# A change to a kernel

A Trainium2 kernel in raw Bass. Each change is traced through the code before it is run; then its result is given, and at the end why.

## The inputs

From the reference program:

~~~python
D_MODEL = 1024
BATCH = 1
SEQ = 512
DEPTH = 1
N_MIXERS = 2
POOL_EXPAND = 2
D_POOL = POOL_EXPAND * D_MODEL
POOL_WINDOWS = (2, 4, 8, 16)
N_POOL_GROUPS = len(POOL_WINDOWS)
POOL_GROUP = D_POOL // N_POOL_GROUPS
HEAD_DIM = 64
N_HEADS = D_MODEL // HEAD_DIM
N_KV = 4
HPG = N_HEADS // N_KV
D_ATT = N_HEADS * HEAD_DIM
D_KV = N_KV * HEAD_DIM
N_BRANCH = 3
CMP_BLOCK = 32
CMP_STRIDE = 16
CMP_HIDDEN = 4 * HEAD_DIM
SEL_BLOCK = 64
SEL_TOPN = 8
WINDOW = 256
Q_BLOCK = 64
NSA_SPLITS = (D_ATT, D_KV, D_KV, D_KV, D_KV, D_KV, D_KV, D_ATT, N_BRANCH * N_HEADS)
NSA_VALUE_SLOTS = (2, 4, 6)
D_NSA_IN = sum(NSA_SPLITS)
N_POOL_LAYERS = (DEPTH + N_MIXERS - 1) // N_MIXERS
N_NSA_LAYERS = DEPTH // N_MIXERS
DN_ALPHA = (2.0 * DEPTH) ** 0.25
DN_BETA = (8.0 * DEPTH) ** -0.25
LN_EPS = 1e-5
NEG_INF = -1e30
FORCE_SCORE = 1e9
CHUNK = 64
MIX_WIDTH = D_MODEL
CONV_W = MIX_WIDTH // 2
LRU_W = MIX_WIDTH - CONV_W
N_CONV_HEADS = 8
N_LRU_HEADS = 8
CONV_HD = CONV_W // N_CONV_HEADS
def setup_inputs(seed=0):
    out = dict(first_inputs(seed))
    for name, value in second_inputs(seed + 1).items():
        if name != "x":
            out[name + "_2"] = value
    return out
def setup_inputs(seed=0):
    import zlib
    import numpy as np
    out = dict(_drawn_inputs(seed))
    spreads = {}
    factors = {'pool_scale': 8.0,
     'norm1_g_2': 5.534,
     'conv_b_b_2': 3.409,
     'b_r_2': 21.672,
     'b_i_2': 8.0,
     'gn_a_2': 52.439,
     'gn_b_2': 59.463,
     'norm2_g_2': 25.721,
     'final_g_2': 25.55}
    for name, (base, spread) in spreads.items():
        noise = np.random.default_rng([zlib.crc32(name.encode()), seed]).standard_normal(out[name].shape)
        drawn = base * np.exp(spread * noise) if base else spread * noise
        out[name] = __import__('jax').numpy.asarray(drawn.astype(out[name].dtype))
    for name, factor in factors.items():
        out[name] = (out[name] * factor).astype(out[name].dtype)
    return out
~~~

## The kernel

This version passes the check below. Parts that the changes do not touch are left out, as marked.

~~~python
import concourse.bass as bass
from concourse import mybir
from contextlib import ExitStack
P = 128
T = 512
NT = T // P
DM = 1024
KD = DM // P
WINDOWS = (2, 4, 8, 16)
NG = len(WINDOWS)
GC = 4
PAD = 16
NKP = NG * GC
ADA_W = 512
ADA_K = KD // 2
PAIRS = (2, 3, 3, 2)
PAIR0 = (0, 2, 5, 8, 10)
NPAIR = 12
ADA_RING = 2
ADA_ACC = 3
WSLOTS = 4
NIN = NG * 8
NWO = 16
NRES = 6
NSEQ = NIN + NWO - NRES
FIRST2 = NIN + NWO
NJ = 4
XR, GR, GCT, XA, GB = range(5)
HEADS = 8
TOPK = 16
NKEYS = 128
DKH = 64
RING = 8
EARLY = 3
STEPS = NT * HEADS
BATCH = 2
LN_EPS = 1e-5
EPS = 1e-6
ALPHA = 2.0 ** 0.25
LOWEST = -3.0e38
C_C, C_SCALE = 0, 8
C_CONVA, C_CONVB = 24, 36
C_CBB, C_BR, C_BI, C_LAM, C_GNA, C_GNB, NPAR = 52, 56, 60, 64, 68, 72, 76
def mixers_and_peer(nc, x, xT, par, ln_g, ln_b, w_in, w_grp, w_out, w_ada, b_ada, norm1, w_in2,
                    w_r, w_i, w_out2, norm2, w_q, keysT, experts, final_g, out):
    f32, u32, f32r = mybir.dt.float32, mybir.dt.uint32, mybir.dt.float32r
    ALU, ACT, AX = mybir.AluOpType, mybir.ActivationFunctionType, mybir.AxisListType
    with ExitStack() as ctx:
        def sb(name, shape, dt=f32):
            return ctx.enter_context(nc.sbuf_tensor(name, shape, dt))
        def sem(name):
            return ctx.enter_context(nc.semaphore(name))
        XRES = (nc.sbuf_base + 31) // 32 * 32
        xres = sb("xres", [P, NT, DM])
        ada = sb("ada", [P, 6, DM])
        LNW = (nc.sbuf_base + 31) // 32 * 32
        lnw = sb("lnw", [P, 2, DM])
        ident = sb("ident", [P, P])
# ... lines 59 to 63 left out
        stats = sb("stats", [P, 17])
# ... lines 65 to 67 left out
        KB = 256
        ARENA = (nc.sbuf_base + 31) // 32 * 32
        arena = sb("arena", [P, 156 * KB])
        def view(kb, n):
            at = int(kb * KB)
            return arena[:, at:at + n]
        def parts(name, kb, slots, n):
            t = nc.alloc_sbuf_tensor_at(name, [P, slots, 2, n], f32r, offset=ARENA + int(kb * 1024))
            return t
# ... lines 77 to 108 left out
        xtmp = view(128, DM)
        junk2 = view(151, DM)
        wq = view(0, KD * DM).rearrange("p (k f) -> p k f", k=KD)
        ring = view(32, RING * 2 * DM).rearrange("p (r f) -> p r f", r=RING)
        outb = view(96, DM)
        diag = view(100, RING * P).rearrange("p (r f) -> p r f", r=RING)
        h2 = view(108, (NT + 1) * DM).rearrange("p (t f) -> p t f", t=NT + 1)
        cur = view(132, 2 * NKEYS).rearrange("p (c n) -> p c n", c=2)
        cand = view(133, TOPK * TOPK).rearrange("p (a b) -> p a b", a=TOPK)
        hot = view(134, TOPK * 2 * TOPK).rearrange("p (k c a) -> p k c a", k=TOPK, c=2)
        rest = view(136, 2 * NKEYS)
        gate, dots, acts = (view(137 + 0.125 * i, 2 * TOPK).rearrange("p (e n) -> p e n", e=2) for i in range(3))
        idxf = view(137.5, TOPK)
        keys = view(144, HEADS * NKEYS).rearrange("p (h n) -> p h n", h=HEADS)
        h2T = lnw[:, 0, :].rearrange("p (k f) -> p k f", k=KD)
        qT = ada[:, 0, 0:2 * P].rearrange("p (a t) -> p a t", a=2)
        h2next = ada[:, 1, :]
        h2cur = ada[:, 2, :]
        fing = ada[:, 3, :]
        def hl_of(n):
            if NSEQ <= n < FIRST2:
                i = n - NSEQ
                return wres_hl[:, i, :, :] if i < 4 else wres2_hl[:, i - 4, :, :]
            r = n % WSLOTS
            if r < WSLOTS - 1:
                return w_hl[:, r, :, :]
            return w_hl_lnw[:, :, :] if n < NSEQ else w_hl_top[:, :, :]
# ... lines 136 to 149 left out
        def mm_count(n):
            return n + 1 if n < NSEQ else n + 1 - NRES
        def ada_bank(p):
            if p >= PAIR0[NG]:
                return ps[6 + p - PAIR0[NG]]
            g = max(g for g in range(NG) if PAIR0[g] <= p)
            return ps[4 + p - PAIR0[g]]
# ... lines 157 to 159 left out
        best = sb("best", [P, TOPK])
# ... lines 161 to 165 left out
        esum = sb("esum", [P, 1])
        idx = sb("idx", [P, 2, TOPK], u32)
        ps = [ctx.enter_context(nc.psum_tensor(f"ps{i}", [P, T], f32)) for i in range(8)]
# ... lines 169 to 180 left out
        bd_in, keys_in, wout2_in, wq_in, fing_in = map(sem, ("bd_in", "keys_in", "wout2_in", "wq_in", "fing_in"))
        consts = sem("consts")
        vconsts = sem("vconsts")
# ... lines 184 to 202 left out
        cx_ready, yb_ready, ya_ready, yT_ready = map(sem, ("cx_ready", "yb_ready", "ya_ready", "yT_ready"))
        v_ready = sem("v_ready")
        tanh_ready = sem("tanh_ready")
        om_ready, om_root = sem("om_ready"), sem("om_root")
        var_ready, row_ready, root_ready = sem("var_ready"), sem("row_ready"), sem("root_ready")
        rn_ready = sem("rn_ready")
        h2n_ready = sem("h2n_ready")
        y2_mm, y2_read, h2_ready, h2_tr, h2T_ready = map(
            sem, ("y2_mm", "y2_read", "h2_ready", "h2_tr", "h2T_ready"))
        q_mm, q_copied, score_mm, score_ready = map(sem, ("q_mm", "q_copied", "score_mm", "score_ready"))
        arr = [sem(f"arr{r}") for r in range(RING)]
        slot_free = sem("slot_free")
        pool_go = sem("pool_go")
        vec_go = sem("vec_go")
        best_ready, exp_ready, idx_ready = map(sem, ("best_ready", "exp_ready", "idx_ready"))
        dots_done, gelu_done, diag_ready = map(sem, ("dots_done", "gelu_done", "diag_ready"))
        tile_mm, tile_read = sem("tile_mm"), sem("tile_read")
        out_ready, out_stored, outb_free = sem("out_ready"), sem("out_stored"), sem("outb_free")
        block = ctx.enter_context(nc.Block())
        def row_on_all(row):
            return row.rearrange("(a n) -> a n", a=1).to_broadcast([P, DM])
        @block.sync
        def _(sp):
            def load_chunk(n):
                if n < NSEQ:
                    if n >= WSLOTS:
                        sp.wait_ge(w_mm, n - WSLOTS + 1)
                elif n >= FIRST2 + WSLOTS:
                    sp.wait_ge(w_mm, mm_count(n - WSLOTS))
                if n < NIN:
                    src = w_in[n // 8, n % 8, :, :]
                elif n < FIRST2:
                    src = w_out[n - NIN, :, :]
                else:
                    src = w_in2[(n - FIRST2) // 5, (n - FIRST2) % 5, :, :]
                sp.dma_start(raw_of(n), src).then_inc(raw_arrival(n)[0], 16)
            for k in range(0, KD, 2):
                sp.dma_start(xT_s[:, k:k + 2, :], xT[k * P:(k + 2) * P, :].rearrange("(k p) t -> p k t", p=P)).then_inc(xT_in[k // 2], 16)
                if k == 0:
                    load_chunk(0)
                    sp.dma_start(pars[:, :], par).then_inc(par_in, 16)
            for n in range(1, NIN + 6):
                load_chunk(n)
            sp.wait_ge(yin_ready, NKP)
            for n in range(NSEQ, NSEQ + 4):
                load_chunk(n)
            load_chunk(NIN + 6)
            sp.wait_ge(grp_mm, NKP)
            for t in range(NT):
                sp.dma_start(xres[:, t, :], x[t * P:(t + 1) * P, :]).then_inc(x_in, 16)
            for n in range(NIN + 7, NSEQ):
                load_chunk(n)
            sp.wait_ge(ada_acc, 2 * NPAIR)
            for n in range(NSEQ + 4, FIRST2):
                load_chunk(n)
            sp.wait_ge(w_mm, 40)
            sp.dma_start(lnw[:, 0, :], row_on_all(ln_g)).then_inc(ln_in, 16)
            sp.dma_start(lnw[:, 1, :], row_on_all(ln_b)).then_inc(ln_in, 16)
            sp.wait_ge(w_mm, NSEQ)
            for n in range(FIRST2, FIRST2 + WSLOTS - 1):
                load_chunk(n)
            sp.wait_ge(yout_mm, NT)
            load_chunk(FIRST2 + WSLOTS - 1)
            sp.wait_ge(bd_zero, 2)
            for e in range(2):
                r = slice(64 * e, 64 * e + 64)
                sp.dma_start(bdr[r, :, r], w_r[e, :, :, :]).then_inc(bd_in, 16)
                sp.dma_start(bdi[r, :, r], w_i[e, :, :, :]).then_inc(bd_in, 16)
            sp.dma_start(keys.rearrange("p h n -> p (h n)"), keysT).then_inc(keys_in, 16)
            for n in range(FIRST2 + WSLOTS, FIRST2 + 5 * NJ):
                load_chunk(n)
                if n == FIRST2 + 6:
                    sp.wait_ge(h1_tr, NT)
                    sp.dma_start(wout2.rearrange("p k f -> p (k f)"), w_out2).then_inc(wout2_in, 16)
            sp.wait_ge(w_mm, mm_count(FIRST2 + 5 * NJ - 1))
            sp.dma_start(wq.rearrange("p k f -> p (k f)"), w_q).then_inc(wq_in, 16)
            sp.wait_ge(h2_ready, NT)
            sp.dma_start(fing, row_on_all(final_g)).then_inc(fing_in, 16)
            with sp.Fori(0, NT, 1) as t:
                for half in range(2):
                    sp.wait_ge(out_ready, 2 * t + half + 1)
                    c = slice(half * T, (half + 1) * T)
                    sp.dma_start(out[bass.ds(t * P, P), c], outb[:, c]).then_inc(out_stored, 16)
                sp.wait_ge(out_stored, 32 * t + 32)
                sp.sem_inc(outb_free, 1)
        @block.gpsimd
        def _(pool):
            nc.gpsimd.memset(ident[:, :], 0.0).then_inc(consts, 1)
            nc.gpsimd.memset(ones[:, :], 1.0).then_inc(consts, 1)
            nc.gpsimd.iota(iota16[:, :], pattern=[[1, TOPK]], base=0, channel_multiplier=0,
                           allow_small_or_imprecise_dtypes=True).then_inc(consts, 1)
            nc.gpsimd.iota(invcnt[:, :], pattern=[[1, PAD]], base=1, channel_multiplier=0,
                           allow_small_or_imprecise_dtypes=True).then_inc(consts, 1)
            pool.wait_ge(consts, 4)
            nc.gpsimd.affine_select(out=ident[:, :], in_=ident[:, :], compare_op=ALU.not_equal, fill=1.0,
                                    base=0, pattern=[[-1, P]], channel_multiplier=1).then_inc(consts, 1)
            def load_ada(b):
                if b >= ADA_RING:
                    pool.wait_ge(ada_acc, b - ADA_RING + 1)
                pool.dma_start(adaring[:, b % ADA_RING, :, :].rearrange("p k f -> p (k f)"),
                               w_ada[b, :, :]).then_inc(ada_arr[b % ADA_RING], 16)
            def load_grp(g):
                if g:
                    pool.wait_ge(grp_mm, GC * g)
                pool.dma_start(wgrp.rearrange("p c d -> p (c d)"), w_grp[g, :, :]).then_inc(grp_arr, 16)
            pool.wait_ge(x_hi, KD)
            load_ada(0)
            load_ada(1)
            load_grp(0)
            for n in range(6):
                pool.dma_start(ada[:, n, :], row_on_all(b_ada[n * DM:(n + 1) * DM])).then_inc(bada_in, 16)
            pool.dma_start(ntmp, row_on_all(norm1)).then_inc(ntmp_in, 16)
            for b in range(ADA_RING, 2 * NPAIR):
                load_ada(b)
                for g in range(1, NG):
                    if b == 2 * PAIR0[g] + 1:
                        load_grp(g)
                if b == 2 * PAIR0[2] + 3:
                    pool.wait_ge(ada_added, 4)
                    pool.dma_start(ntmp, row_on_all(norm2)).then_inc(ntmp_in, 16)
            pool.wait_ge(yout_mm, NT)
            nc.gpsimd.memset(bdr, 0.0).then_inc(bd_zero, 1)
            nc.gpsimd.memset(bdi, 0.0).then_inc(bd_zero, 1)
            pool.wait_ge(w_mm, mm_count(FIRST2 + 5 * NJ - 1))
            with pool.Fori(0, STEPS // 2, 1) as i:
                for e in range(2):
                    pool.wait_ge(idx_ready, 2 * i + e + 1)
                    pool.sem_inc(pool_go, 1)
                    for n in range(TOPK):
                        pool.wait_ge(slot_free, 2 * TOPK * i + TOPK * e + n + 1)
                        pool.sem_inc(pool_go, 1)
                        nc.gpsimd.indirect_dma_start(
                            ring[:, n % RING, :], None, experts,
                            bass.IndirectOffsetOnAxis(ap=idx[:, e, n:n + 1], axis=0)).then_inc(arr[n % RING], 16)
        @block.tensor
        def _(pe):
            mm = nc.tensor.matmul
            def split_mm(dst, lhs, rhs, first, final):
                mm(dst, lhsT=lhs[0], rhs=rhs[0], start=first, stop=False)
                mm(dst, lhsT=lhs[0], rhs=rhs[1], start=False, stop=False)
                return mm(dst, lhsT=lhs[1], rhs=rhs[0], start=False, stop=final)
            def chunk_mm(dst, w, x_hl, tok=slice(0, T), x_ready=None):
                for k in range(KD):
                    if x_ready is not None:
# ... lines 347 to 352 left out
            pe.wait_ge(consts, 5)
            pe.wait_ge(vconsts, 1)
            def sum_ada(p):
                pe.wait_ge(ada_acc, 2 * p + 2)
                mm(ada_bank(p)[:, :], lhsT=ones[:, :], rhs=adaacc[:, p % ADA_ACC, :], start=True,
                   stop=True).then_inc(acc_mm, 1)
            for g in range(NG):
                for s in range(2 * GC):
# ... lines 361 to 471 left out
            def transpose_h2(src, bank):
                for k in range(KD):
                    last = nc.tensor.transpose(ps[bank + k // 4][:, (k % 4) * P:(k % 4 + 1) * P],
                                               src[:, k * P:(k + 1) * P], ident[:, :])
                last.then_inc(h2_tr, 1)
            def query(h, bank):
                for k in range(KD):
                    last = mm(ps[bank][:, 0:P], lhsT=wq[:, k, (h % HEADS) * P:(h % HEADS + 1) * P],
                              rhs=h2T[:, k, :], start=(k == 0), stop=(k == KD - 1))
                last.then_inc(q_mm, 1)
            def score(h, bank):
                for c in range(2):
                    r = slice(DKH * c, DKH * c + DKH)
                    last = mm(ps[bank + c][:, 0:NKEYS], lhsT=qT[r, h % 2, :], rhs=keys[r, h % HEADS, :],
                              start=True, stop=True)
                last.then_inc(score_mm, 1)
            pe.wait_ge(h2_ready, 1)
            transpose_h2(h2[:, 0, :], 0)
            pe.wait_ge(wq_in, 16)
            pe.wait_ge(keys_in, 16)
            pe.wait_ge(h2T_ready, 2)
            query(0, 0)
            query(1, 1)
            pe.wait_ge(q_copied, 1)
            score(0, 6)
            pe.sem_inc(slot_free, EARLY)
            wout2_mm(2, 0, True)
            pe.wait_ge(q_copied, 2)
            pe.wait_ge(y2_read, 2)
            score(1, 2)
            wout2_mm(2, 0, False)
            wout2_mm(2, 1, True)
            wout2_mm(2, 1, False)
            pe.wait_ge(score_ready, 2)
            for half in range(2):
                for early in (True, False):
                    wout2_mm(3, half, early)
            pe.wait_ge(y2_mm, 2 * NT)
            pe.sem_inc(slot_free, RING - EARLY)
            pe.wait_ge(y2_read, NT)
            pe.sem_inc(tile_read, 2)
            pe.wait_ge(vconsts, 2)
            with pe.Fori(0, NT, 1) as t:
                pe.wait_ge(tile_read, 2 * t + 2)
                for e in range(HEADS):
                    h = e + 2
                    for n in range(TOPK):
                        pe.wait_ge(diag_ready, t * (HEADS * TOPK) + TOPK * e + n + 1)
                        for half in range(2):
                            last = mm(ps[half][:, :], lhsT=diag[:, n % RING, :],
                                      rhs=ring[:, n % RING, DM + half * T:DM + (half + 1) * T],
                                      start=(e == 0 and n == 0), stop=(e == HEADS - 1 and n == TOPK - 1))
                            if e == HEADS - 1 and n == TOPK - 1 and half == 0:
                                last.then_inc(tile_mm, 1)
                        last.then_inc(slot_free, 1)
                        if n == 1:
                            if h == HEADS:
                                pe.wait_ge(h2T_ready, 2 * t + 4)
                            query(h, 2 + h % 2)
                        if n == 5:
                            pe.wait_ge(q_copied, HEADS * t + h + 1)
                            pe.wait_ge(score_ready, 2 * HEADS * t + 2 * (h - 1))
                            score(h, 4 + 2 * (h % 2))
                        if n == 7 and h == HEADS - 1:
                            pe.wait_ge(h2n_ready, t + 1)
                            transpose_h2(h2next, 2)
        @block.scalar
        def _(act):
            def hi_part(n):
                act.wait_ge(*raw_arrival(n))
                nc.scalar.copy(hl_of(n)[:, 0, :], raw_of(n)).then_inc(hi_ready, 1)
            hi_part(0)
            for k in range(KD):
                act.wait_ge(xT_in[k // 2], 16)
                nc.scalar.copy(xT_hl[:, k, 0, :], xT_s[:, k, :]).then_inc(x_hi, 1)
            hi_part(1)
            act.wait_ge(par_in, 16)
            nc.scalar.activation(cact[:, :], pars[:, C_C:C_C + KD], ACT.Silu).then_inc(cact_ready, 1)
            act.wait_ge(vconsts, 1)
            def grp_hi_parts(g, *chunks):
                for c in chunks:
                    act.wait_ge(grp_arr, 16 * g + 16)
                    if g:
                        act.wait_ge(grp_mm, GC * g)
                    nc.scalar.copy(wgrp_hi[:, c, :], wgrp[:, c, :]).then_inc(grp_hi, 1)
                    act.wait_ge(m_ready, GC * g + c + 1)
                    nc.scalar.copy(pooled_hi[:, c, :], pooled[:, c, :]).then_inc(grp_hi, 1)
            for g in range(NG):
                for s in range(GC):
                    hi_part(8 * g + s + 2)
                    act.wait_ge(w_mm, 8 * g + s + 1)
                    if g:
                        act.wait_ge(m_ready, GC * (g - 1) + s + 1)
                    nc.scalar.copy(upad[:, s, PAD:], ps[s][:, :]).then_inc(u_ready, 1)
                    if g == 0 and s == 1:
                        act.wait_ge(lam_one, 1)
                        nc.scalar.activation(lscr[:, 0, :], lscr[:, 0, :], ACT.Exp, scale=-1.0).then_inc(lam_exp, 1)
                    if g == 0 and s == 2:
                        act.wait_ge(lam_one, 2)
# ... lines 571 to 581 left out
            def yin_hi_part(c):
                act.wait_ge(yin_ready, c + 1)
                nc.scalar.copy(yin_hi[:, c, :], yin[:, c, :]).then_inc(yin_hi_ready, 1)
# ... lines 585 to 591 left out
            def root_of_squares(row, junk, nth):
                act.wait_ge(row_ready, nth)
                nc.scalar.activation(junk, row, ACT.Square, accum_out=stats[:, 14:15])
                act.drain()
                nc.scalar.activation(stats[:, 14:15], stats[:, 14:15], ACT.Sqrt, scale=1.0 / DM,
                                     bias=stats[:, 15:16]).then_inc(root_ready, 1)
# ... lines 598 to 620 left out
            def next_hi(i):
                if i + 3 < 5 * NJ:
                    hi_part(FIRST2 + i + 3)
            for j in range(NJ):
# ... lines 625 to 641 left out
                nc.scalar.activation(rt[:, 0:T], rt[:, 0:T], ACT.Tanh,
                                     scale=lrate[:, j:j + 1]).then_inc(tanh_ready, 1)
                act.wait_ge(w_mm, NSEQ + 5 * j + GCT + 1)
                nc.scalar.copy(gcs[:, 0:T], ps[GCT][:, :]).then_inc(gc_copied, 1)
                next_hi(5 * j + GCT)
                next_hi(5 * j + XA)
# ... lines 648 to 659 left out
            head_root(2 * NJ - 1)
            def copy_h2T(nth, bank):
                act.wait_ge(h2_tr, nth)
                for b in range(2):
                    nc.scalar.copy(h2T[:, 4 * b:4 * b + 4, :],
                                   ps[bank + b][:, :].rearrange("p (k f) -> p k f", k=4)).then_inc(h2T_ready, 1)
            def copy_q(h, bank, nth):
                act.wait_ge(q_mm, nth)
                nc.scalar.copy(qT[:, h % 2, :], ps[bank][:, 0:P]).then_inc(q_copied, 1)
            def copy_score(bank, nth):
                act.wait_ge(score_mm, nth)
                for c in range(2):
                    nc.scalar.copy(cur[:, c, :], ps[bank + c][:, 0:NKEYS]).then_inc(score_ready, 1)
            root_of_squares(xres[:, 0, :], junk2, NT + 1)
            copy_h2T(1, 0)
# ... lines 675 to 677 left out
            copy_q(1, 1, 2)
            act.wait_ge(best_ready, 1)
            nc.scalar.activation(best[:, :], best[:, :], ACT.Exp, accum_out=esum[:, :]).then_inc(exp_ready, 1)
            act.wait_ge(idx_ready, 1)
            copy_score(2, 2)
            root_of_squares(xres[:, 2, :], junk2, NT + 3)
            root_of_squares(xres[:, 3, :], junk2, NT + 4)
            act.wait_ge(vconsts, 2)
            with act.Fori(0, NT, 1) as t:
                for e in range(HEADS):
                    step, h = t * HEADS + e, e + 2
                    for b in range(TOPK // BATCH):
                        act.wait_ge(dots_done, step * TOPK + BATCH * (b + 1))
                        nc.scalar.activation(acts[:, e % 2, BATCH * b:BATCH * (b + 1)],
                                             dots[:, e % 2, BATCH * b:BATCH * (b + 1)], ACT.Gelu).then_inc(gelu_done, 1)
                        if b == 1:
                            copy_q(h, 2 + h % 2, HEADS * t + h + 1)
                        if b == 2 and h == HEADS - 2:
                            act.wait_ge(h2_tr, t + 1)
                            nc.scalar.copy(h2next, h2[:, t + 1, :]).then_inc(h2n_ready, 1)
                        if b == 3:
                            act.wait_ge(best_ready, step + 2)
                            nc.scalar.activation(best[:, :], best[:, :], ACT.Exp,
                                                 accum_out=esum[:, :]).then_inc(exp_ready, 1)
                            act.wait_ge(idx_ready, step + 2)
                            copy_score(4 + 2 * (h % 2), HEADS * t + h + 1)
                        if b == 5 and h == HEADS - 1:
                            copy_h2T(t + 2, 2)
                root_of_squares(outb, junk2, 2 * NT + 1 + t)
        @block.vector
        def _(dve):
            tt, ts, stt = nc.vector.tensor_tensor, nc.vector.tensor_scalar, nc.vector.scalar_tensor_tensor
            for b in (upad[:, :, 0:PAD], wa[:, 0:PAD], wb[:, 0:PAD]):
                nc.vector.memset(b, 0.0)
            nc.vector.memset(stats[:, 15:16], EPS)
# ... lines 713 to 720 left out
            def lo_part(n):
                dve.wait_ge(hi_ready, n + 1)
                tt(hl_of(n)[:, 1, :], raw_of(n), hl_of(n)[:, 0, :].bitcast(f32), ALU.subtract).then_inc(lo_ready, 1)
            lo_part(0)
            for k in range(KD):
                dve.wait_ge(x_hi, k + 1)
                tt(xT_hl[:, k, 1, :], xT_s[:, k, :], xT_hl[:, k, 0, :].bitcast(f32), ALU.subtract).then_inc(x_lo, 1)
            lo_part(1)
            dve.wait_ge(consts, 5)
# ... lines 730 to 734 left out
            dve.drain()
            tt(lscr[:, 0, :], lam, lscr[:, 1, :], ALU.max).then_inc(lam_one, 1)
            dve.drain()
            ts(lscr[:, 1, :], lscr[:, 1, :], 0.0, None, ALU.max)
            def lam_tail(part):
                if part == 0:
                    dve.wait_ge(lam_exp, 1)
                    ts(lscr[:, 0, :], lscr[:, 0, :], 1.0, None, ALU.add).then_inc(lam_one, 1)
                if part == 1:
                    dve.wait_ge(lam_ln, 1)
                    tt(lrate[:, :], lscr[:, 0, :], lscr[:, 1, :], ALU.add)
                    dve.drain()
                    ts(lrate[:, :], lrate[:, :], -4.0, None, ALU.mult).then_inc(lrate_ready, 1)
            def ada_half(b):
                p, dst = b // 2, adaacc[:, b // 2 % ADA_ACC, :]
# ... lines 750 to 789 left out
            def yin_lo_part(c):
                dve.wait_ge(yin_hi_ready, c + 1)
                tt(yin_lo[:, c, :], yin[:, c, :], yin_hi[:, c, :].bitcast(f32), ALU.subtract).then_inc(yin_lo_ready, 1)
# ... lines 793 to 861 left out
            def inverse_root(col, nth):
                dve.wait_ge(root_ready, nth)
                nc.vector.reciprocal(stats[:, col:col + 1], stats[:, col:col + 1])
                dve.drain()
# ... lines 866 to 901 left out
            def par(col, j):
                return pars[:, col + j:col + j + 1]
# ... lines 904 to 910 left out
            def next_lo(i):
                if i < 5 * NJ:
                    lo_part(FIRST2 + i)
# ... lines 914 to 966 left out
            def make_h2(t):
                dve.wait_ge(y2_mm, 2 * t + 2)
                row, hrow = xres[:, t, :], h2[:, t, :]
                dve.drain()
                for half in range(2):
                    c = slice(half * T, (half + 1) * T)
                    last = tt(xtmp[:, c], ps[2 * t + half][:, :], ada[:, 2, c], ALU.mult)
                last.then_inc(y2_read, 1)
                dve.drain()
                tt(row, row, xtmp, ALU.add).then_inc(row_ready, 1)
                dve.drain()
                tt(hrow, row, ada[:, 4, :], ALU.mult)
                inverse_root(14, 2 * NT + t + 1)
                stt(hrow, hrow, stats[:, 14:15], ada[:, 3, :], ALU.mult, ALU.add).then_inc(h2_ready, 1)
# ... lines 981 to 983 left out
            def choose(part, to):
                dve.drain()
                if part < 2:
                    c = part
                    nc.vector.max(topv[:, c, 0:8], cur[:, c, :])
                    dve.drain()
                    nc.vector.max_index(topi[:, c, 0:8], topv[:, c, 0:8], cur[:, c, :])
                    nc.vector.match_replace(rest[:, 0:NKEYS], topv[:, c, 0:8], cur[:, c, :], LOWEST)
                    dve.drain()
                    nc.vector.max(topv[:, c, 8:16], rest[:, 0:NKEYS])
                    dve.drain()
                    nc.vector.max_index(topi[:, c, 8:16], topv[:, c, 8:16], rest[:, 0:NKEYS])
                    dve.drain()
                    ts(topf[:, c, :], topi[:, c, :], float(NKEYS) if c == 0 else 1.0, None, ALU.mult)
                if part == 2:
                    tt(cand, topv[:, 0, :].unsqueeze(2).to_broadcast([P, TOPK, TOPK]),
                       topv[:, 1:2, :].to_broadcast([P, TOPK, TOPK]), ALU.add)
                    dve.drain()
                    nc.vector.max(best[:, 0:8], cf)
                    dve.drain()
                    nc.vector.max_index(bpos[:, 0:8], best[:, 0:8], cf)
                    nc.vector.match_replace(rest, best[:, 0:8], cf, LOWEST)
                if part == 3:
                    nc.vector.max(best[:, 8:16], rest)
                    dve.drain()
                    nc.vector.max_index(bpos[:, 8:16], best[:, 8:16], rest)
                    nc.vector.tensor_copy(top1[:, :], best[:, 0:1])
                    dve.drain()
                    ts(ab[:, :, 0], bpos[:, :], 4, None, ALU.logical_shift_right)
                    ts(ab[:, :, 1], bpos[:, :], TOPK - 1, None, ALU.bitwise_and)
                    ts(best[:, :], best[:, :], top1[:, 0:1], None, ALU.subtract).then_inc(best_ready, 1)
                    dve.drain()
                    nc.vector.tensor_copy(abf[:, :, :], ab[:, :, :])
                if part == 4:
                    tt(hot, abf[:, :, :].unsqueeze(3).to_broadcast([P, TOPK, 2, TOPK]),
                       iota16[:, :].unsqueeze(1).unsqueeze(1).to_broadcast([P, TOPK, 2, TOPK]), ALU.is_equal)
                    dve.drain()
                    tt(hot, hot, topf[:, :, :].unsqueeze(1).to_broadcast([P, TOPK, 2, TOPK]), ALU.mult)
                    dve.drain()
                    nc.vector.tensor_reduce(idxf, hot.rearrange("p k c a -> p k (c a)"), AX.X, ALU.add)
                    dve.drain()
                    nc.vector.tensor_copy(idx[:, to, :], idxf).then_inc(idx_ready, 1)
                if part == 5:
                    nc.vector.reciprocal(esum[:, :], esum[:, :])
                    dve.drain()
                    ts(gate[:, to, :], best[:, :], esum[:, 0:1], None, ALU.mult)
                    dve.drain()
            dve.wait_ge(score_ready, 2)
            for part in range(5):
                choose(part, 0)
            dve.wait_ge(exp_ready, 1)
            choose(5, 0)
            make_h2(2)
            dve.wait_ge(score_ready, 4)
            choose(0, 1)
            choose(1, 1)
            make_h2(3)
            nc.vector.memset(h2[:, NT, :], 0.0)
            dve.drain()
            dve.sem_inc(vconsts, 1)
            dve.sem_inc(outb_free, 1)
            nc.vector.tensor_copy(h2cur, h2[:, 0, :])
            dve.drain()
            beside = {0: 2, 1: 3, 2: 4, 4: 5, 5: 0, 6: 1}
            with dve.Fori(0, NT, 1) as t:
                with dve.Fori(0, HEADS // 2, 1) as i:
                    for e in range(2):
                        step = t * HEADS + i * 2 + e
                        for b in range(TOPK // BATCH):
                            for n in range(BATCH * b, BATCH * (b + 1)):
                                dve.wait_ge(arr[n % RING], step * (16 * TOPK // RING) + 16 * (n // RING + 1))
                                urow = ring[:, n % RING, 0:DM]
                                nc.vector.tensor_tensor_reduce(
                                    out=urow, in0=urow, in1=h2cur, scale=1.0, scalar=0.0, op0=ALU.mult,
                                    op1=ALU.add, accum_out=dots[:, e, n:n + 1]).then_inc(dots_done, 1)
                            if b in beside:
                                part = beside[b]
                                if part == 0:
                                    dve.wait_ge(score_ready, 2 * step + 6)
                                    dve.sem_inc(vec_go, 1)
                                if part == 5:
                                    dve.wait_ge(exp_ready, step + 2)
                                    dve.sem_inc(vec_go, 1)
                                choose(part, 1 - e)
                            dve.wait_ge(gelu_done, step * (TOPK // BATCH) + b + 1)
                            for n in range(BATCH * b, BATCH * (b + 1)):
                                ts(diag[:, n % RING, :], ident[:, :], acts[:, e, n:n + 1], gate[:, e, n:n + 1],
                                   ALU.mult, ALU.mult).then_inc(diag_ready, 1)
                dve.wait_ge(fing_in, 16)
                dve.wait_ge(outb_free, t + 1)
                for half in range(2):
                    if half == 0:
                        dve.wait_ge(tile_mm, t + 1)
                    else:
                        dve.wait_ge(slot_free, (t + 1) * (HEADS * TOPK) + RING)
                    c = slice(half * T, (half + 1) * T)
                    tt(outb[:, c], ps[half][:, :], ada[:, 5, c], ALU.mult).then_inc(tile_read, 1)
                    dve.drain()
                    last = tt(outb[:, c], outb[:, c], xres[:, t, c], ALU.add)
                last.then_inc(row_ready, 1)
                nc.vector.tensor_copy(h2cur, h2[:, t + 1, :])
                inverse_root(14, 3 * NT + 1 + t)
                for half in range(2):
                    c = slice(half * T, (half + 1) * T)
                    stt(outb[:, c], outb[:, c], stats[:, 14:15], fing[:, c], ALU.mult, ALU.mult).then_inc(out_ready, 1)
_OUT = (1, T, DM)
def kernel(**inputs):
    import numpy as np
    import concourse.bacc as bacc
    from concourse.bass_utils import run_bass_kernel_spmd
    a = {k: np.asarray(v) for k, v in inputs.items()}
    def channels(v):
        v = v.reshape(-1, v.shape[-1] // P, P)
        return v.transpose(2, 1, 0).reshape(P, -1)
    def k_major(w):
        return w.reshape(-1, P, w.shape[-1]).transpose(1, 0, 2).reshape(P, -1)
    w_in = a["pool_w_in"][0].reshape(KD, P, 2, NG, GC, P)
    w_in = w_in.transpose(3, 2, 4, 1, 0, 5).reshape(NG, 2 * GC, P, DM)
    w_in2 = a["w_in_2"][0].reshape(KD, P, 5, NJ, P)
    w_in2 = w_in2[:, :, [3, 4, 1, 2, 0]].transpose(3, 2, 1, 0, 4).reshape(NJ, 5, P, DM)
    w_ada = a["w_ada_2"][0].reshape(2, ADA_K, P, NPAIR, ADA_W).transpose(3, 0, 2, 1, 4).reshape(2 * NPAIR, P, ADA_K * ADA_W)
    arrays = {
        "x": a["x"][0],
        "xT": a["x"][0].T,
        "par": np.concatenate([
            channels(a["c_2"]), channels(a["pool_scale"]), channels(a["conv_a_w_2"][0]),
            channels(a["conv_b_w_2"][0]), channels(a["conv_b_b_2"]), channels(a["b_r_2"].reshape(1, -1)),
            channels(a["b_i_2"].reshape(1, -1)), channels(a["lru_lambda_2"].reshape(1, -1)), channels(a["gn_a_2"]),
            channels(a["gn_b_2"])], axis=1),
        "ln_g": a["ln_g"][0], "ln_b": a["ln_b"][0],
        "w_in": w_in,
        "w_grp": a["pool_w_grp"][0].reshape(NG, GC, P, T).transpose(0, 2, 1, 3).reshape(NG, P, GC * T),
        "w_out": a["pool_w_out"][0].reshape(8, 2, P, 2, T).transpose(3, 0, 2, 1, 4).reshape(NWO, P, DM),
        "w_ada": w_ada,
        "b_ada": a["b_ada_2"][0], "norm1": a["norm1_g_2"][0],
        "w_in2": w_in2,
        "w_r": a["w_r_2"][0].reshape(NJ, 2, 64, 64).transpose(1, 2, 0, 3),
        "w_i": a["w_i_2"][0].reshape(NJ, 2, 64, 64).transpose(1, 2, 0, 3),
        "w_out2": k_major(a["w_out_2"][0]), "norm2": a["norm2_g_2"][0],
        "w_q": k_major(a["w_q_2"][0]),
        "keysT": a["sub_keys_2"][0].transpose(1, 3, 0, 2).reshape(P, HEADS * NKEYS),
        "experts": np.concatenate([a["expert_u_2"][0], a["expert_v_2"][0]], axis=1),
        "final_g": a["final_g_2"],
    }
    nc = bacc.Bacc("TRN2", target_bir_lowering=False, num_devices=1)
    feeds, args = {}, []
    for name, v in arrays.items():
        v = np.ascontiguousarray(v)
        feeds[f"in_{name}"] = v
        args.append(nc.dram_tensor(f"in_{name}", v.shape, mybir.dt.from_np(v.dtype), kind="ExternalInput").ap())
    args.append(nc.dram_tensor("out_x", (T, DM), mybir.dt.float32, kind="ExternalOutput").ap())
    mixers_and_peer(nc, *args)
    r = run_bass_kernel_spmd(nc, [feeds], core_ids=[0])
    return r.results[0]["out_x"].reshape(_OUT)
~~~

## The check

Each version is built for the chip and then run in the instruction-level simulator with its race detector on. The run must end, and the outputs must be finite and agree with the reference within bounds. A version can fail by a data race, a semaphore race, a deadlock, NaN or inf, wrong values, a read of memory that it has not written, or a refusal by the build. The simulator fills memory that was never written with NaN and refuses most reads of bytes that still belong to an earlier tile.

## Change 1, to the kernel above

~~~diff
--- before.py
+++ after.py
@@ -112,7 +112,7 @@
         ring = view(32, RING * 2 * DM).rearrange("p (r f) -> p r f", r=RING)
         outb = view(96, DM)
         diag = view(100, RING * P).rearrange("p (r f) -> p r f", r=RING)
-        h2 = view(108, (NT + 1) * DM).rearrange("p (t f) -> p t f", t=NT + 1)
+        h2 = view(108, NT * DM).rearrange("p (t f) -> p t f", t=NT)
         cur = view(132, 2 * NKEYS).rearrange("p (c n) -> p c n", c=2)
         cand = view(133, TOPK * TOPK).rearrange("p (a b) -> p a b", a=TOPK)
         hot = view(134, TOPK * 2 * TOPK).rearrange("p (k c a) -> p k c a", k=TOPK, c=2)
@@ -122,8 +122,6 @@
         keys = view(144, HEADS * NKEYS).rearrange("p (h n) -> p h n", h=HEADS)
         h2T = lnw[:, 0, :].rearrange("p (k f) -> p k f", k=KD)
         qT = ada[:, 0, 0:2 * P].rearrange("p (a t) -> p a t", a=2)
-        h2next = ada[:, 1, :]
-        h2cur = ada[:, 2, :]
         fing = ada[:, 3, :]
         def hl_of(n):
             if NSEQ <= n < FIRST2:
@@ -206,18 +204,17 @@
         om_ready, om_root = sem("om_ready"), sem("om_root")
         var_ready, row_ready, root_ready = sem("var_ready"), sem("row_ready"), sem("root_ready")
         rn_ready = sem("rn_ready")
-        h2n_ready = sem("h2n_ready")
         y2_mm, y2_read, h2_ready, h2_tr, h2T_ready = map(
             sem, ("y2_mm", "y2_read", "h2_ready", "h2_tr", "h2T_ready"))
         q_mm, q_copied, score_mm, score_ready = map(sem, ("q_mm", "q_copied", "score_mm", "score_ready"))
         arr = [sem(f"arr{r}") for r in range(RING)]
         slot_free = sem("slot_free")
-        pool_go = sem("pool_go")
-        vec_go = sem("vec_go")
         best_ready, exp_ready, idx_ready = map(sem, ("best_ready", "exp_ready", "idx_ready"))
         dots_done, gelu_done, diag_ready = map(sem, ("dots_done", "gelu_done", "diag_ready"))
         tile_mm, tile_read = sem("tile_mm"), sem("tile_read")
-        out_ready, out_stored, outb_free = sem("out_ready"), sem("out_stored"), sem("outb_free")
+        out_ready, out_stored = sem("out_ready"), sem("out_stored")
+        def acc_bank(t, half):
+            return ps[4 * (t % 2) + half]
         block = ctx.enter_context(nc.Block())
         def row_on_all(row):
             return row.rearrange("(a n) -> a n", a=1).to_broadcast([P, DM])
@@ -278,13 +275,12 @@
             sp.dma_start(wq.rearrange("p k f -> p (k f)"), w_q).then_inc(wq_in, 16)
             sp.wait_ge(h2_ready, NT)
             sp.dma_start(fing, row_on_all(final_g)).then_inc(fing_in, 16)
-            with sp.Fori(0, NT, 1) as t:
+            for t in range(NT):
                 for half in range(2):
                     sp.wait_ge(out_ready, 2 * t + half + 1)
                     c = slice(half * T, (half + 1) * T)
-                    sp.dma_start(out[bass.ds(t * P, P), c], outb[:, c]).then_inc(out_stored, 16)
-                sp.wait_ge(out_stored, 32 * t + 32)
-                sp.sem_inc(outb_free, 1)
+                    sp.dma_start(out[t * P:(t + 1) * P, c], outb[:, c]).then_inc(out_stored, 16)
+            sp.wait_ge(out_stored, 32 * NT)
         @block.gpsimd
         def _(pool):
             nc.gpsimd.memset(ident[:, :], 0.0).then_inc(consts, 1)
@@ -324,16 +320,13 @@
             nc.gpsimd.memset(bdr, 0.0).then_inc(bd_zero, 1)
             nc.gpsimd.memset(bdi, 0.0).then_inc(bd_zero, 1)
             pool.wait_ge(w_mm, mm_count(FIRST2 + 5 * NJ - 1))
-            with pool.Fori(0, STEPS // 2, 1) as i:
-                for e in range(2):
-                    pool.wait_ge(idx_ready, 2 * i + e + 1)
-                    pool.sem_inc(pool_go, 1)
-                    for n in range(TOPK):
-                        pool.wait_ge(slot_free, 2 * TOPK * i + TOPK * e + n + 1)
-                        pool.sem_inc(pool_go, 1)
-                        nc.gpsimd.indirect_dma_start(
-                            ring[:, n % RING, :], None, experts,
-                            bass.IndirectOffsetOnAxis(ap=idx[:, e, n:n + 1], axis=0)).then_inc(arr[n % RING], 16)
+            for step in range(STEPS):
+                pool.wait_ge(idx_ready, step + 1)
+                for n in range(TOPK):
+                    pool.wait_ge(slot_free, TOPK * step + n + 1)
+                    nc.gpsimd.indirect_dma_start(
+                        ring[:, n % RING, :], None, experts,
+                        bass.IndirectOffsetOnAxis(ap=idx[:, step % 2, n:n + 1], axis=0)).then_inc(arr[n % RING], 16)
         @block.tensor
         def _(pe):
             mm = nc.tensor.matmul
@@ -509,32 +502,33 @@
             pe.wait_ge(y2_mm, 2 * NT)
             pe.sem_inc(slot_free, RING - EARLY)
             pe.wait_ge(y2_read, NT)
-            pe.sem_inc(tile_read, 2)
-            pe.wait_ge(vconsts, 2)
-            with pe.Fori(0, NT, 1) as t:
-                pe.wait_ge(tile_read, 2 * t + 2)
-                for e in range(HEADS):
-                    h = e + 2
-                    for n in range(TOPK):
-                        pe.wait_ge(diag_ready, t * (HEADS * TOPK) + TOPK * e + n + 1)
-                        for half in range(2):
-                            last = mm(ps[half][:, :], lhsT=diag[:, n % RING, :],
-                                      rhs=ring[:, n % RING, DM + half * T:DM + (half + 1) * T],
-                                      start=(e == 0 and n == 0), stop=(e == HEADS - 1 and n == TOPK - 1))
-                            if e == HEADS - 1 and n == TOPK - 1 and half == 0:
-                                last.then_inc(tile_mm, 1)
-                        last.then_inc(slot_free, 1)
-                        if n == 1:
-                            if h == HEADS:
-                                pe.wait_ge(h2T_ready, 2 * t + 4)
-                            query(h, 2 + h % 2)
-                        if n == 5:
-                            pe.wait_ge(q_copied, HEADS * t + h + 1)
-                            pe.wait_ge(score_ready, 2 * HEADS * t + 2 * (h - 1))
-                            score(h, 4 + 2 * (h % 2))
-                        if n == 7 and h == HEADS - 1:
-                            pe.wait_ge(h2n_ready, t + 1)
-                            transpose_h2(h2next, 2)
+            for step in range(STEPS):
+                t, e, h = step // HEADS, step % HEADS, step + 2
+                if e == 0 and t >= 2:
+                    pe.wait_ge(tile_read, 2 * (t - 1))
+                for n in range(TOPK):
+                    pe.wait_ge(diag_ready, TOPK * step + n + 1)
+                    for half in range(2):
+                        last = mm(acc_bank(t, half)[:, :], lhsT=diag[:, n % RING, :],
+                                  rhs=ring[:, n % RING, DM + half * T:DM + (half + 1) * T],
+                                  start=(e == 0 and n == 0), stop=(e == HEADS - 1 and n == TOPK - 1))
+                        if e == HEADS - 1 and n == TOPK - 1 and half == 0:
+                            last.then_inc(tile_mm, 1)
+                    last.then_inc(slot_free, 1)
+                    if n == 1 and h < STEPS:
+                        if h % HEADS == 0:
+                            pe.wait_ge(h2T_ready, 2 * (h // HEADS) + 2)
+                        query(h, 2 + h % 2)
+                    if n == 5 and h < STEPS:
+                        pe.wait_ge(q_copied, h + 1)
+                        pe.wait_ge(score_ready, 2 * (h - 1))
+                        for c in range(2):
+                            r = slice(DKH * c, DKH * c + DKH)
+                            last = mm(ps[6 + h % 2][:, c * NKEYS:(c + 1) * NKEYS], lhsT=qT[r, h % 2, :],
+                                      rhs=keys[r, h % HEADS, :], start=True, stop=True)
+                        last.then_inc(score_mm, 1)
+                    if n == 7 and e == HEADS - 3 and t + 1 < NT:
+                        transpose_h2(h2[:, t + 1, :], 2)
         @block.scalar
         def _(act):
             def hi_part(n):
@@ -682,28 +676,29 @@
             copy_score(2, 2)
             root_of_squares(xres[:, 2, :], junk2, NT + 3)
             root_of_squares(xres[:, 3, :], junk2, NT + 4)
-            act.wait_ge(vconsts, 2)
-            with act.Fori(0, NT, 1) as t:
-                for e in range(HEADS):
-                    step, h = t * HEADS + e, e + 2
-                    for b in range(TOPK // BATCH):
-                        act.wait_ge(dots_done, step * TOPK + BATCH * (b + 1))
-                        nc.scalar.activation(acts[:, e % 2, BATCH * b:BATCH * (b + 1)],
-                                             dots[:, e % 2, BATCH * b:BATCH * (b + 1)], ACT.Gelu).then_inc(gelu_done, 1)
-                        if b == 1:
-                            copy_q(h, 2 + h % 2, HEADS * t + h + 1)
-                        if b == 2 and h == HEADS - 2:
-                            act.wait_ge(h2_tr, t + 1)
-                            nc.scalar.copy(h2next, h2[:, t + 1, :]).then_inc(h2n_ready, 1)
-                        if b == 3:
-                            act.wait_ge(best_ready, step + 2)
-                            nc.scalar.activation(best[:, :], best[:, :], ACT.Exp,
-                                                 accum_out=esum[:, :]).then_inc(exp_ready, 1)
-                            act.wait_ge(idx_ready, step + 2)
-                            copy_score(4 + 2 * (h % 2), HEADS * t + h + 1)
-                        if b == 5 and h == HEADS - 1:
-                            copy_h2T(t + 2, 2)
-                root_of_squares(outb, junk2, 2 * NT + 1 + t)
+            for step in range(STEPS):
+                t, e, h = step // HEADS, step % HEADS, step + 2
+                for b in range(TOPK // BATCH):
+                    act.wait_ge(dots_done, step * TOPK + BATCH * (b + 1))
+                    nc.scalar.activation(acts[:, e % 2, BATCH * b:BATCH * (b + 1)],
+                                         dots[:, e % 2, BATCH * b:BATCH * (b + 1)], ACT.Gelu).then_inc(gelu_done, 1)
+                    if b == 1 and h < STEPS:
+                        copy_q(h, 2 + h % 2, h + 1)
+                    if b == 3 and step + 1 < STEPS:
+                        act.wait_ge(best_ready, step + 2)
+                        nc.scalar.activation(best[:, :], best[:, :], ACT.Exp,
+                                             accum_out=esum[:, :]).then_inc(exp_ready, 1)
+                    if b == 3 and h < STEPS:
+                        act.wait_ge(idx_ready, step + 2)
+                        act.wait_ge(score_mm, h + 1)
+                        for c in range(2):
+                            nc.scalar.copy(cur[:, c, :],
+                                           ps[6 + h % 2][:, c * NKEYS:(c + 1) * NKEYS]).then_inc(score_ready, 1)
+                    if b == 5 and e == HEADS - 3 and t + 1 < NT:
+                        copy_h2T(t + 2, 2)
+                    if b == 5 and e == 1 and t:
+                        root_of_squares(outb, junk2, 2 * NT + t)
+            root_of_squares(outb, junk2, 3 * NT)
         @block.vector
         def _(dve):
             tt, ts, stt = nc.vector.tensor_tensor, nc.vector.tensor_scalar, nc.vector.scalar_tensor_tensor
@@ -1038,54 +1033,55 @@
             choose(0, 1)
             choose(1, 1)
             make_h2(3)
-            nc.vector.memset(h2[:, NT, :], 0.0)
-            dve.drain()
-            dve.sem_inc(vconsts, 1)
-            dve.sem_inc(outb_free, 1)
-            nc.vector.tensor_copy(h2cur, h2[:, 0, :])
-            dve.drain()
-            beside = {0: 2, 1: 3, 2: 4, 4: 5, 5: 0, 6: 1}
-            with dve.Fori(0, NT, 1) as t:
-                with dve.Fori(0, HEADS // 2, 1) as i:
-                    for e in range(2):
-                        step = t * HEADS + i * 2 + e
-                        for b in range(TOPK // BATCH):
-                            for n in range(BATCH * b, BATCH * (b + 1)):
-                                dve.wait_ge(arr[n % RING], step * (16 * TOPK // RING) + 16 * (n // RING + 1))
-                                urow = ring[:, n % RING, 0:DM]
-                                nc.vector.tensor_tensor_reduce(
-                                    out=urow, in0=urow, in1=h2cur, scale=1.0, scalar=0.0, op0=ALU.mult,
-                                    op1=ALU.add, accum_out=dots[:, e, n:n + 1]).then_inc(dots_done, 1)
-                            if b in beside:
-                                part = beside[b]
-                                if part == 0:
-                                    dve.wait_ge(score_ready, 2 * step + 6)
-                                    dve.sem_inc(vec_go, 1)
-                                if part == 5:
-                                    dve.wait_ge(exp_ready, step + 2)
-                                    dve.sem_inc(vec_go, 1)
-                                choose(part, 1 - e)
-                            dve.wait_ge(gelu_done, step * (TOPK // BATCH) + b + 1)
-                            for n in range(BATCH * b, BATCH * (b + 1)):
-                                ts(diag[:, n % RING, :], ident[:, :], acts[:, e, n:n + 1], gate[:, e, n:n + 1],
-                                   ALU.mult, ALU.mult).then_inc(diag_ready, 1)
-                dve.wait_ge(fing_in, 16)
-                dve.wait_ge(outb_free, t + 1)
-                for half in range(2):
-                    if half == 0:
+            def output(t, piece):
+                if piece < 2:
+                    if piece == 0:
                         dve.wait_ge(tile_mm, t + 1)
+                        if t:
+                            dve.wait_ge(out_stored, 32 * t)
                     else:
                         dve.wait_ge(slot_free, (t + 1) * (HEADS * TOPK) + RING)
-                    c = slice(half * T, (half + 1) * T)
-                    tt(outb[:, c], ps[half][:, :], ada[:, 5, c], ALU.mult).then_inc(tile_read, 1)
-                    dve.drain()
-                    last = tt(outb[:, c], outb[:, c], xres[:, t, c], ALU.add)
-                last.then_inc(row_ready, 1)
-                nc.vector.tensor_copy(h2cur, h2[:, t + 1, :])
-                inverse_root(14, 3 * NT + 1 + t)
-                for half in range(2):
-                    c = slice(half * T, (half + 1) * T)
-                    stt(outb[:, c], outb[:, c], stats[:, 14:15], fing[:, c], ALU.mult, ALU.mult).then_inc(out_ready, 1)
+                    c = slice(piece * T, (piece + 1) * T)
+                    tt(outb[:, c], acc_bank(t, piece)[:, :], ada[:, 5, c], ALU.mult).then_inc(tile_read, 1)
+                if piece == 2:
+                    dve.drain()
+                    for half in range(2):
+                        c = slice(half * T, (half + 1) * T)
+                        last = tt(outb[:, c], outb[:, c], xres[:, t, c], ALU.add)
+                    last.then_inc(row_ready, 1)
+                if piece == 3:
+                    dve.wait_ge(fing_in, 16)
+                    inverse_root(14, 3 * NT + 1 + t)
+                    for half in range(2):
+                        c = slice(half * T, (half + 1) * T)
+                        stt(outb[:, c], outb[:, c], stats[:, 14:15], fing[:, c],
+                            ALU.mult, ALU.mult).then_inc(out_ready, 1)
+            beside = {0: 2, 1: 3, 2: 4, 4: 5, 5: 0, 6: 1}
+            for step in range(STEPS):
+                t, e = step // HEADS, step % HEADS
+                for b in range(TOPK // BATCH):
+                    for n in range(BATCH * b, BATCH * (b + 1)):
+                        dve.wait_ge(arr[n % RING], 16 * (step * TOPK // RING + n // RING + 1))
+                        urow = ring[:, n % RING, 0:DM]
+                        nc.vector.tensor_tensor_reduce(
+                            out=urow, in0=urow, in1=h2[:, t, :], scale=1.0, scalar=0.0, op0=ALU.mult,
+                            op1=ALU.add, accum_out=dots[:, e % 2, n:n + 1]).then_inc(dots_done, 1)
+                    if b in beside:
+                        part = beside[b]
+                        if step + (2 if part < 2 else 1) < STEPS:
+                            if part == 0:
+                                dve.wait_ge(score_ready, 2 * step + 6)
+                            if part == 5:
+                                dve.wait_ge(exp_ready, step + 2)
+                            choose(part, (step + 1) % 2)
+                    elif t and e < 2:
+                        output(t - 1, 2 * e + b // 4)
+                    dve.wait_ge(gelu_done, step * (TOPK // BATCH) + b + 1)
+                    for n in range(BATCH * b, BATCH * (b + 1)):
+                        ts(diag[:, n % RING, :], ident[:, :], acts[:, e % 2, n:n + 1], gate[:, e % 2, n:n + 1],
+                           ALU.mult, ALU.mult).then_inc(diag_ready, 1)
+            for piece in range(4):
+                output(NT - 1, piece)
 _OUT = (1, T, DM)
 def kernel(**inputs):
     import numpy as np
~~~

### Trace

1. Hunks in order.
- `h2` shrinks to NT rows; `h2next`, `h2cur` go.
- Semaphores `h2n_ready`, `pool_go`, `vec_go`, `outb_free` go; `acc_bank(t, half)` = `ps[4*(t%2)+half]` is new.
- Sync: store loop unrolled; one final `out_stored >= 128`.
- Pool: gather loop unrolled, `idx[:, step % 2]`.
- PE: unrolled; accumulators in banks 0,1 or 4,5; both score halves in `ps[6 + h%2]`; transposes read `h2[:, t+1]`; waits on `vconsts`, `h2n_ready` and the seed of `tile_read` go.
- ACT: unrolled; score copies from `ps[6 + h%2]`; the root of tile t-1 moves to e=1, b=5.
- DVE: unrolled; dots read `h2[:, t, :]`; `output(t-1, piece)` is spread over e=0,1; it waits `out_stored >= 32*t`.

2. Do the two in-loop score matmuls share a bank from different row tiles? For c=0, `r = slice(0,64)`: `qT[0:64]`, `keys[0:64]`, output `ps[6+h%2][:, 0:128]`. For c=1, `r = slice(64,128)`, output `[:, 128:256]` of the same tensor. `ps[i]` is [128, 512] fp32, 2 KiB per partition, exactly one bank. The Trainium skill ("TensorE: Matmul & The Clock Gate") states that the row tile follows the operands' start partition, so these are row tiles 0 and 64, and that matmuls in distinct row groups run concurrently. Both have M=128, so both write all four quadrants. No wait stands between them; `then_inc(score_mm, 1)` sits on the second only. The Trainium skill ("PSUM — Partial Sum Buffer") states that different row tiles may not access one bank at the same time, that software must synchronise them, and that such writes raise the collision error at four or more columns; here N=128. The unchanged `score()` uses `ps[bank + c]`, a bank per row tile. Start and completion in program order does not prevent overlap in time. First occurrence: step 0, n=5, h=2, bank 6; it repeats for h=2..31. This is a PSUM bank conflict that no line closes.

3. Do the `start=True` flags also spoil values? The second matmul clears the bits of the bank, not the data, and neither group accumulates further. Columns 0:128 keep their data, so this point closes; only the conflict of step 2 remains.

4. Score bank reuse against ACT's reads. PE waits `score_ready >= 2*(h-1)`, met when heads 0..h-2 are copied. Bank 6+h%2 last held head h-2. For h=2, the wait is 2, head 0's copies from banks 6 and 7. For h=3, the wait is 4, and bank 7's last score reader was head 0. For h=31, the wait is 60, head 29 in bank 7. ACT reads after `score_mm >= h+1`: the prologue gives 2, h=2 gives 3. ACT reading bank 6 while PE writes bank 7 is on different banks. `wout2_mm(3, ...)` wrote banks 6,7, read by `make_h2(3)`; the PE's first loop wait, `diag_ready >= 1`, comes from a DVE op after dots that follow `make_h2(3)`. The body of `wout2_mm` is left out.

5. Accumulator banks. Tile 0 uses 0,1, tile 1 uses 4,5 (last read by `make_h2(2)`, long before), tile 2 reuses 0,1 after `tile_read >= 2*(2-1) = 2`, the two reads of `output(0,0)` and `output(0,1)`. Tile 3 waits 4, the reads of tile 1. With the seed `sem_inc(tile_read, 2)` removed these counts are exact. Piece 0 waits `tile_mm >= t+1`; piece 1 waits `slot_free >= 128*(t+1)+8`, the 8 seeds plus the last matmul of tile t. Scores no longer use banks 4,5. Ordered throughout.

6. Placement of the pieces. b outside `beside` is 3 and 7. At e=0: pieces 0 (b=3) and 1 (b=7); at e=1: pieces 2 and 3. When `b in beside` but the guard fails (steps 30, 31), the `elif` is not taken, which is harmless since e is 6 or 7. Piece 0 at step 8 needs PE to finish step 7, whose diags were all issued earlier, so no cycle forms.

7. Root handshake. The earlier counts lie in omitted lines; the passing loop paired ACT's `row_ready >= 2*NT+1+t` with DVE's `root_ready >= 3*NT+1+t`. New: ACT at tile t waits `2*NT+t`, that is 9 for tile 0, same pairing; the tail waits 12 for tile 3. DVE raises `row_ready` at e=1, b=3, before the dots of b=5 that ACT needs. DVE at b=7 waits `root_ready`, which ACT gives right after gelu b=5. ACT needs nothing later from DVE there. No deadlock, and `stats[:, 14:15]` is rewritten only after the next `row_ready`, which follows the `stt` of piece 3 by a tile.

8. `out_stored >= 32*t`: can different increments meet it? For t=1 only tile 0's two stores can be in flight, because tile 1's stores need `out_ready >= 3`, raised after this wait. So 32 is the full count of both. The Trainium skill ("DMA: Bandwidth & Descriptors") warns that a shared semaphore misleads at a partial count; here later DMAs cannot yet exist. Piece 1 comes after piece 0 on DVE and is covered too. Sound.

9. `h2` reads. PE's transpose at step 5 reads `h2[:, 1]` with no `h2_ready` wait; it follows `diag_ready` waits on DVE ops issued after all `make_h2` calls, with `choose` drains between. DVE's first dot reads `h2[:, 0, :]`, written by `make_h2(0)` several drains earlier. `h2[:, 1]` is first read at step 8, `h2[:, 3]` at step 24. The largest index is t+1=3 under `t + 1 < NT`; in bounds.

10. Banks 2,3 and `h2T`. Transposes at e=5, n=7 overwrite banks 2,3 after `q_copied >= h+1` at n=5, so both q copies are done. `copy_h2T(t+2, 2)` waits `h2_tr >= t+2`; `query(8)` at step 6 waits `h2T_ready >= 4`, h=24 waits 8. The final total is 2+6=8. Closed.

11. Tail counts. `idx_ready`: 1 plus steps 0..30 gives 32; pool's largest wait is 32. `best_ready` and `exp_ready` reach 32, waited as step+2 for step ≤ 30. `score_ready`: 64 total; DVE part 0 at step 29 waits 64. `arr`: `16*(2*step + n//8 + 1)`, equal to the old formula. `slot_free`: pool's largest wait is 512 of 520. Every wait is reachable, and the largest values match those of the looped version. The removed `pool_go` and `vec_go` had no waiter.

12. Weighing. Counts, indices and cross-engine orderings close in steps 4 to 11. The one open fault is step 2: two row tiles writing one PSUM bank with nothing between them, present on every schedule from step 0, n=5. The code is fully unrolled now; the Trainium skill does not say that program length is limited. The version is expected to fail by a PSUM bank conflict on bank 6 at the first in-loop score.

Verdict before the run: it fails with a data race (chance of passing: 14 in 100).

### Result

The version failed with a data race.

~~~text
PsumBankConflict: PSUM bank conflict (core 0): PE WRITE(ps6) and the earlier PE WRITE(ps6) both use PSUM bank 6, partitions 0-31, and nothing orders them: the earlier instruction is PE instruction #2045 and engine PE is only synchronized with PE instructions through #2036. PSUM collision: two Tensor Engine matmuls from different row tiles (stationary operands at SBUF partitions 0 and 64, tiling mode 64x128) write the same PSUM bank quadrant (partitions 0-127 and 0-127) without ordering. The PE array runs different row tiles of one tiling mode concurrently; on trn2 this is NRT error 1004 (PSUM_COLLISION) at 4 or more fp32 columns per matmul and silently wrong sums at 1-2 columns.
Prior Instruction I-4674 :  PE Matmult wait:S[score_ready]>=2 out=[dt.float32@ps6_set:[[512, 128], [1, 128]]] in=[dt.float32@arena_set+37120:[[39936, 64], [1, 128]], dt.float32@ada_set:[[6144, 64], [1, 128]]] start_tensor_calc=True stop_tensor_calc=True tile_size=(64, 128) tile_position=(0, 0) 
Current Instruction I-4675 :  PE Matmult out=[dt.float32@ps6_set+128:[[512, 128], [1, 128]]] in=[dt.float32@arena_set+2593024:[[39936, 64], [1, 128]], dt.float32@ada_set+393216:[[6144, 64], [1, 128]]] start_tensor_calc=True stop_tensor_calc=True tile_size=(64, 128) tile_position=(64, 0)  update:S[score_mm]++1
~~~

## Trying a fix

Step 2 found this fault: I-4674 and I-4675 are its c=0 and c=1 score matmuls for h=2, at tile positions (0, 0) and (64, 0), both writing `ps6`. A repair needs one bank per row tile; the try also adds a `score_ready` wait covering the previous head.

~~~diff
--- before.py
+++ after.py
@@ -522,10 +522,6 @@
                     if n == 5 and h < STEPS:
                         pe.wait_ge(q_copied, h + 1)
-                        pe.wait_ge(score_ready, 2 * (h - 1))
-                        for c in range(2):
-                            r = slice(DKH * c, DKH * c + DKH)
-                            last = mm(ps[6 + h % 2][:, c * NKEYS:(c + 1) * NKEYS], lhsT=qT[r, h % 2, :],
-                                      rhs=keys[r, h % HEADS, :], start=True, stop=True)
-                        last.then_inc(score_mm, 1)
+                        pe.wait_ge(score_ready, 2 * h)
+                        score(h, 6)
                     if n == 7 and e == HEADS - 3 and t + 1 < NT:
                         transpose_h2(h2[:, t + 1, :], 2)
@@ -691,8 +687,5 @@
                     if b == 3 and h < STEPS:
                         act.wait_ge(idx_ready, step + 2)
-                        act.wait_ge(score_mm, h + 1)
-                        for c in range(2):
-                            nc.scalar.copy(cur[:, c, :],
-                                           ps[6 + h % 2][:, c * NKEYS:(c + 1) * NKEYS]).then_inc(score_ready, 1)
+                        copy_score(6, h + 1)
                     if b == 5 and e == HEADS - 3 and t + 1 < NT:
                         copy_h2T(t + 2, 2)
~~~

In the loop, the scores' rows 0 to 63 now write only bank 6 and rows 64 to 127 only bank 7. Both banks serve every head, so the try waits for `score_ready >= 2 * h`; ACT makes those copies a step earlier, before the gelu behind this step's diags, so no cycle forms. At h=2, `y2_read` and `diag_ready` order the `make_h2(3)` reads. Accumulators keep 0, 1, 4, 5. Remaining risk: a fault in the unrolled loops that this conflict hid. Chance of passing: 88 in 100.

The patched version passed the check.

The run confirms that one bank per row tile removes the conflict; the patched version was not run on a chip. The patch cures the fault; it gives up the change's packing of both halves into one bank and, with it, the alternation of the score bank from head to head. "A repair needs one bank per row tile" is too strong: a semaphore wait between the two matmuls would order them as well. "Both banks serve every head" is false: `score(1, 2)` puts head 1 in banks 2 and 3. "A step earlier" fails at h=2, whose wait counts `copy_score(2, 2)`, made before the loop. The copies of head 0's scores and the calls that make rows 0 and 1 of `h2` stand in left-out lines, as does the body of `wout2_mm`, so the try's argument at h=2 rests partly on them. No run tested the new wait alone.

## Why change 1 failed

The deciding rule comes from the Trainium skill ("PSUM — Partial Sum Buffer"): different row tiles must not write one bank × quadrant at once, and disjoint columns do not help. Before the change, `score()` wrote `ps[bank + c]`, one bank per row tile, which protected the pair.

A chip would be harmed: the skill page reports error 1004 at four or more columns, and these matmuls write 128.

The trace in hindsight. The forecast was right, and step 2 decided it. Step 11 is false in "the largest values match those of the looped version". The looped DVE waited `score_ready >= 2*31+6 = 68` and `exp_ready >= 33`; the new maxima are 64 and 32. Step 4's "Bank 6+h%2 last held head h-2" does not hold for h=3, since `score(1, 2)` put head 1 in banks 2 and 3; the step's own next lines give bank 7's last reader correctly. Step 9's "first read at step 8" and "at step 24" hold for DVE's dots alone; PE's transposes read `h2[:, 1]` at step 5 and `h2[:, 3]` at step 21. Steps 4, 7 and 9 rested partly on left-out lines: the body of `wout2_mm` and head 0's score copies, the earlier root counts, and the first two `make_h2` calls. The trace named no second fault. The patched version changes only the score banks and the `score_ready` wait before them, so in the simulator it supports the orderings of steps 5 to 10 and the reachability of the waits in step 11, and settles step 12's doubt about program length.

To carry over. When a change reassigns PSUM banks for matmuls of one tiling mode whose stationary operands start at different partitions (here 0 and 64), check that each row tile writes its own bank or quadrant, or that a semaphore wait or an explicit drain stands between them. Disjoint columns of one bank and PE program order do not separate them.
